# A change to a kernel

A Trainium2 kernel in raw Bass. Each change is traced through the code before it is run; then its result is given, and at the end why.

## The inputs

From the reference program:

~~~python
D_MODEL = 1024
BATCH = 1
SEQ = 256
DEPTH = 2
DEC_BATCH = 8
DEC_SEQ = 8
PAST_LEN = 2048
PAGE_SIZE = 128
A_HEADS = 8
A_HEAD_DIM = 64
A_WIDTH = A_HEADS * A_HEAD_DIM
DECAY_LORA = 64
AAA_LORA = 64
GATE_LORA = 128
A_PROJ = 3 * A_WIDTH + DECAY_LORA + AAA_LORA + GATE_LORA
B_BLOCKS = 8
B_WIDTH = 512
B_BLOCK = B_WIDTH // B_BLOCKS
CONV_W = 4
LRU_C = 8.0
C_HEADS = 4
C_KDIM = 128
C_VDIM = 128
C_KWIDTH = C_HEADS * C_KDIM
C_WIDTH = C_HEADS * C_VDIM
CHUNK = 64
N_IN = A_PROJ + 2 * B_WIDTH + 2 * C_KWIDTH + 2 * C_WIDTH + 3 * D_MODEL
D_FF = 2816
RMS_EPS = 1e-6
GN_EPS = 64e-5
kernel_name = 'hybrid_rwkv7_rglru_hgrn2_decode_step'
~~~

The reference program's inputs, by name, type and shape:

~~~text
x_prompt: float32 [1, 256, 1024]
x_sample: float32 [8, 8, 1024]
state_rwkv: float32 [2, 8, 8, 64, 64]
state_shift: float32 [2, 8, 1792]
state_lru: float32 [2, 8, 512]
state_conv: float32 [2, 8, 3, 512]
state_hgrn: float32 [2, 8, 4, 128, 128]
ffn1_pre_g: float32 [2, 1024]
ffn1_post_g: float32 [2, 1024]
ffn1_wg: float32 [2, 1024, 2816]
ffn1_wu: float32 [2, 1024, 2816]
ffn1_wd: float32 [2, 2816, 1024]
mix_pre_g: float32 [2, 1024]
mix_post_g: float32 [2, 1024]
w_in: float32 [2, 1024, 7936]
rwkv_mu: float32 [2, 1792]
rwkv_w0: float32 [2, 512]
rwkv_w2: float32 [2, 64, 512]
rwkv_a0: float32 [2, 512]
rwkv_a2: float32 [2, 64, 512]
rwkv_g2: float32 [2, 128, 512]
rwkv_k_k: float32 [2, 512]
rwkv_k_a: float32 [2, 512]
rwkv_r_k: float32 [2, 8, 64]
rwkv_ln_g: float32 [2, 512]
rwkv_ln_b: float32 [2, 512]
lru_conv_w: float32 [2, 4, 512]
lru_conv_b: float32 [2, 512]
lru_wa: float32 [2, 8, 64, 64]
lru_ba: float32 [2, 512]
lru_wx: float32 [2, 8, 64, 64]
lru_bx: float32 [2, 512]
lru_lam: float32 [2, 512]
hgrn_lb_logits: float32 [2, 512]
hgrn_norm_g: float32 [2, 512]
proj_a: float32 [2, 512, 1024]
proj_b: float32 [2, 512, 1024]
proj_c: float32 [2, 512, 1024]
w_out: float32 [2, 1024, 1024]
ffn2_pre_g: float32 [2, 1024]
ffn2_post_g: float32 [2, 1024]
ffn2_wg: float32 [2, 1024, 2816]
ffn2_wu: float32 [2, 1024, 2816]
ffn2_wd: float32 [2, 2816, 1024]
~~~

## The kernel

This version passes the check below. Parts that the changes do not touch are left out, as marked.

~~~python
from contextlib import ExitStack
import numpy as np
import concourse.bass as bass
from concourse import mybir
F32 = mybir.dt.float32
F32R = mybir.dt.float32r
U32 = mybir.dt.uint32
ALU = mybir.AluOpType
ACT = mybir.ActivationFunctionType
AX = mybir.AxisListType
P = 128
D = 1024
KD = D // P
L = 2
TP = 256
NB = 8
# ... lines 17 to 23 left out
BLK = 2048
# ... lines 25 to 27 left out
B_F1, B_A, B_B, B_C, B_G0, B_G1, B_PROJ, B_OUT, B_F2, NBLK = 0, 34, 42, 46, 54, 58, 66, 72, 76, 110
# ... lines 29 to 37 left out
NTURN = 2 * (B_G0 - B_B)
NLOAD = (NBLK - (B_G0 - B_B)) // 2
# ... lines 40 to 94 left out
def trunk(nc, xT, wstream, smallw, params, logits, consts, st_shift, st_rwkv, st_lru, st_conv, st_hgrn,
          yT, o_shift, o_rwkv, o_lru, o_conv, o_hgrn):
    ctx = ExitStack()
    with ctx:
# ... lines 99 to 107 left out
        split_store = nc.dram_tensor("split_store", (L * NTURN, P, 1024), F32).ap()
# ... lines 109 to 119 left out
        u, ulo = shared("u", KD, T, views=[("ulo", (KD * T,))])
# ... lines 121 to 146 left out
        ss2, wss = shared("ss2", 2, NB, CH, views=[("wss", (1024,))])
        ss, ssn = ss2[:, 0], ss2[:, 1]
        hs2, wha = shared("hs2", 2, NB, P, views=[("wha", (BLK,))])
        hs, hsn = hs2[:, 0], hs2[:, 1]
        shift_in = sb("shift_in", 14, NB)
        shift_out = sb("shift_out", 14, NB + 1)
        lru_in = sb("lru_in", 4, NB)
        lru_out = sb("lru_out", 4, NB + 1)
        conv_in = sb("conv_in", 4, NB, 3)
        conv_out = sb("conv_out", 4, NB + 1, 3)
        spc = sb("spc", 6, 4)
        ov, hfh, hfl, *whi, ovr = shared("ov", 64, T, views=[("hfh", (KF, T)), ("hfl", (KF, T)), ("whi0", (BLK,)), ("whi1", (BLK,))],
                                         whole=[("ovr", (64, T))])
        gs, h32 = ov[:, 60:62, :], ov[:, 62:64, :]
        gate, pbc, oa, lo = ov[:, 0:24, :], ov[:, 24:48, :], ov[:, 48:52, :], ov[:, 52:64, :]
        ob, oc = pbc[:, 0:4, :], pbc[:, 8:12, :]
        pa = gate[:, 0:14, :]
        logd, cum, cumm, kk0, kp, bb, gam, igam, gamm = (gate[:, 14 + i, :] for i in range(9))
        gate_in = gate[:, 23, :]
        xs, dd = pair[:, 0:3, :], pair[:, 3:6, :]
        kksq, rkr, nrm = (dd[:, i, :] for i in range(3))
        sqf = sq[:, :, :].rearrange("p a t -> p (a t)")
        hof = ho[:, :, :].rearrange("p a t -> p (a t)")
        def chunks(v):
            return v.rearrange("p (c s) -> p c s", c=NCH)
        abq = sqf.rearrange("p (c k s) -> p c k s", c=NCH, k=4)
        ao = [chunks(hof[:, 640 * i:640 * (i + 1)]) for i in range(2)]
        tinv, tinvt = chunks(hof[:, 1280:1920]), chunks(hof[:, 1920:2560])
        y_, ysq = (zs[:, :, :].rearrange("p c s -> p (c s)")[:, i * T:(i + 1) * T] for i in range(2))
        dev, sd = (ktok[:, :, :].rearrange("p c s -> p (c s)")[:, i * T:(i + 1) * T] for i in range(2))
        rsd = btok[:, :, :].rearrange("p c s -> p (c s)")[:, 0:T]
        def streams(v):
            return v.rearrange("p (b v) -> p b v", b=NB)
        ub = streams(zs[:, :, :].rearrange("p c s -> p (c s)")[:, 0:512])
        vb, tmpb = streams(hof[:, 0:512]), streams(hof[:, 640:1152])
        hq, hf, hk = xs[:, 0, :], xs[:, 1, :], xs[:, 2, :]
        pre, suf, gzs = dd[:, 0, :], dd[:, 1, :], dd[:, 2, :]
        qp, ks, att, sgq, sgf, sgz, osb, osq = (ho[:, i, :] for i in range(8))
        qps = qp, zs[:, :, :].rearrange("p c s -> p (c s)")[:, T:2 * T]
        kss = ks, ktok[:, :, :].rearrange("p c s -> p (c s)")[:, T:2 * T]
        vt3 = sqf[:, 0:384].rearrange("p (c v) -> p c v", c=3)
        kt3 = sqf[:, 384:768].rearrange("p (c v) -> p c v", c=3)
        hvb = streams(sqf[:, 768:1792])
        hst = sqf[:, 1792:2048].rearrange("p (b v) -> p b v", b=2)
        hv = ktok[:, :, :].rearrange("p c s -> p (c s)")[:, 0:T]
        hrt = zs[:, :, :].rearrange("p c s -> p (c s)")[:, 0:T]
        hrs = btok[:, :, :].rearrange("p c s -> p (c s)")[:, 0:T]
        XPW = 3 + TP + NB * (3 + TS)
        xp = pair[:, :, :].rearrange("p a t -> p (a t)")[:, 0:4 * XPW].rearrange("p (k n) -> p k n", k=4)
        xc, lr, li, la = gate[:, 8:12, :], sq[:, 4:8, :], ho[:, 0:4, :], ho[:, 4:8, :]
        lth, lb_, lge = lo[:, 0:4, :], lo[:, 4:8, :], lo[:, 8:12, :]
        merged = pbc[:, 12:20, :]
        wpc, wlt = (ovr[:, a:b, :].rearrange("p a t -> p (a t)") for a, b in ((24, 48), (60, 64)))
        branch_hi = [ovr[:, 52:56, :], ovr[:, 56:60, :], uh[:, 0:4, :]]
        branch_lo = [ovr[:, 48:52, :], ovr[:, 24:28, :], ovr[:, 32:36, :]]
        merged_hi, merged_lo = ovr[:, 24:32, :], ovr[:, 36:44, :]
        rooms = {"WA0": wha[:, 0:1024], "WA1": wha[:, 1024:2048], "WB0": whb[:, 0:1024], "WB1": whb[:, 1024:2048],
                 "U0": ulo[:, 0:1024], "U1": ulo[:, 1024:2048], "LO": wlt[:, 0:1024], "SS": wss[:, :],
                 "H0": whi[0][:, 0:1024], "H1": whi[0][:, 1024:2048]}
# ... lines 206 to 212 stand in the diff
            if h < H_A:
                return raw[j % 2][:, 0:KD * P].rearrange("p (k n) -> p k n", k=KD)
            if H_PROJ <= h < H_OUT:
                return raw[j % 2][:, :].rearrange("p (k n) -> p k n", k=4)[:, :, 256 * c:256 * c + 256]
            return raw[j % 2][:, :].rearrange("p (k n) -> p k n", k=KD)[:, :, P * c:P * c + P]
        def split_half(h):
            return [rooms[r].rearrange("p (k n) -> p k n", k=4 if H_PROJ <= h < H_OUT else KD) for r in HOMES[h]]
        dps = ctx.enter_context(nc.psum_tensor("dps", [P, 4, 512], F32))
        mx = ctx.enter_context(nc.psum_tensor("mx", [P, 4, 512], F32))
        mx01 = mx[:, 0:2, :].rearrange("p b n -> p (b n)")
        mx23 = mx[:, 2:4, :].rearrange("p b n -> p (b n)")
        names = """ones_loaded const_loaded lg_loaded prm_loaded prm_ready sw_loaded shift_loaded lru_loaded ss_loaded hs_loaded
        block_done full_done half_done half_hi half_lo branch_hi branch_lo merged_hi merged_lo x_new x_first uh_first u_first sq_ready sq_added sq_last first_done hi_ready lo_ready uh_ready sum_done rt_ready u_ready u_half u_full nh_ready nl_ready x_spilled x_back turn_done turn_hi presplit silu_ready h_ready
        lgexp_in lgexp_out zero_ready pa_ready lora_in_ready lora_act_ready lora_done lora_ready
        kk0_ready kksq_ready kn_done norm_ready rkr_ready rk_done rkv_ready cumm_ready gam_ready ve_ready
        e_ready abq_done abq_ready tok_done tok_ready ao_ready z_done z_ready tinv_done tinvt_done tinv_ready tinvt_ready
        p_done pn_ready u_done uc_ready s_done s_ready y_done ye_ready sp_done spn_ready sy_done su_done
        suc_ready sst_done ye4_ready yt_done yt_ready mean_done dev_ready devsq_ready var_done sd_ready oa_ready
        ss_stored ssn_ready shift_stored shift_out_ready
        xc_ready gelu_ready lg_done lgate_ready spln_ready lam_ready a_ready b2_ready bs_ready ob_ready
        lru_out_ready lru_stored
        hsig_ready hq_ready att_done qk_ready ht_done ht_ready hkt_ready hst1_done hst1_ready
        hb_ready hst_done o_done osq_ready om_done osd_ready oc_ready hs_stored hsn_ready
        merged_ready y_stored lru_free ss_free hs_free""".split()
        S = {n: sem(n) for n in names}
        x_loaded = [sem(f"x_loaded{j}") for j in range(4)]
        w_loaded = [sem("w_loaded0"), sem("w_loaded1")]
        pre_loaded, pre_hi, pre_lo, pre_stored, turn_loaded, low_loaded = (
            [sem(f"{n}{h}") for h in range(2)]
            for n in ("pre_loaded", "pre_hi", "pre_lo", "pre_stored", "turn_loaded", "low_loaded"))
        pair_free = [sem("pair_free0"), sem("pair_free1")]
        def pcol(name, i, n=1):
            a = PCOL[name]
            return prm[:, a + i:a + i + n] if isinstance(i, int) else prm[:, bass.ds(i + a, n)]
        def gain(l, name, i):
            a = PCOL[name] + i
            return prm_all[:, l, a:a + 1]
        def next_norm(l, f):
            if f == 0:
                return l, 1, "mix_pre_g"
            return (l + 1, 0, "ffn1_pre_g") if l < L - 1 else None
        def tiles_at(t, i, n):
            return t[:, i:i + n, :] if isinstance(i, int) else t[:, bass.ds(i, n), :]
        def tile_at(t, i):
            return t[:, i, :] if isinstance(i, int) else t[:, bass.ds(i, 1), :].rearrange("p a t -> p (a t)")
        def wait_block(eng, l, f, j):
            eng.wait_ge(S["block_done"], l * NFF + (j + (B_A * f + 3)))
        def wait_half(eng, l, h):
            eng.wait_ge(S["half_done"], l * NHALF + (h + 1))
        def wait_full(eng, l, j):
            eng.wait_ge(S["full_done"], l * (B_PROJ - B_G0) + (j - B_G0 + 1))
        def wait_turn(eng, l, g):
            eng.wait_ge(S["turn_done"], l * NTURN + (g + 1))
        def landed(l, pair):
            return (l * NLOAD + pair - ((B_G0 - B_B) // 2 if 2 * pair >= B_G0 else 0)) * 16 + 16
        block = ctx.enter_context(nc.Block())
        def product_at(li, c, n=1):
            if li == 1:
                return mx01[:, c * P:(c + n) * P]
            return mx[:, 1, c * P:(c + n) * P] if c < NCH - 1 else mx[:, 3, 0:P]
        @block.sync
        def _(sp):
            sp.dma_start(cst[:, 0:2 * P], consts[:, 0:2 * P]).then_inc(S["ones_loaded"], 16)
            for j in range(4):
                sp.dma_start(x[:, 2 * j:2 * j + 2, :], xT[:, 2 * j:2 * j + 2, :]).then_inc(x_loaded[j], 16)
            def load(l, i, b, s):
                sp.dma_start(raw[s][:, :], wstream[bass.ds(l * NBLK + i * 2 + (b + s), 1), :, :]
                             .rearrange("a p n -> (a p) n")).then_inc(w_loaded[s], 16)
            def raw_free(l, j):
                if j < B_A + 2:
                    sp.wait_ge(S["lo_ready"], l * NFF + (j + 1))
                elif j < B_B + 2 or j >= B_PROJ + 2:
                    sp.wait_ge(S["half_lo"], l * NHALF + (last_half(j - 2) + 1))
                else:
                    wait_full(sp, l, j - 2)
            for l in range(L):
                if l == 0:
                    for s in range(2):
                        load(0, 0, 0, s)
                    sp.dma_start(cst[:, 2 * P:NCONST], consts[:, 2 * P:NCONST]).then_inc(S["const_loaded"], 16)
                with sp.Fori(1 - l, B_A // 2) as i:
                    for s in range(2):
                        sp.wait_ge(S["lo_ready"], l * NFF + i * 2 + (s + 1))
                        load(l, i, 0, s)
                order = mixer_order()
                for j in range(B_A, B_B):
                    s = j % 2
                    raw_free(l, j)
                    load(l, 0, order[j - B_A] - s, s)
                    if j == B_A + 3:
                        sp.wait_ge(S["x_new"], l * 12 + 8)
                        sp.dma_start(yT, x[:, :, :]).then_inc(S["x_spilled"], 16)
                for g in range(NTURN):
                    if g < 2:
                        raw_free(l, B_B + g)
                    else:
                        wait_turn(sp, l, g - 2)
# ... lines 310 to 316 stand in the diff
                    if j < B_G0 + 2:
                        wait_turn(sp, l, NTURN - 2 + j - B_G0)
                    else:
                        raw_free(l, j)
                    load(l, 0, j - j % 2, j % 2)
                    if j == B_G0 + 1:
                        sp.wait_ge(S["x_spilled"], l * 16 + 16)
                        sp.dma_start(x[:, :, :], yT).then_inc(S["x_back"], 16)
                with sp.Fori(0, B_A // 2 - 1) as i:
                    for s in range(2):
                        sp.wait_ge(S["lo_ready"], l * NFF + i * 2 + (B_A + 2 + s + 1))
                        load(l, i, B_F2 + 2, s)
            for j in range(4):
                sp.wait_ge(S["x_new"], 3 * L * 4 + j + 1)
                sp.dma_start(yT[:, 2 * j:2 * j + 2, :], x[:, 2 * j:2 * j + 2, :]).then_inc(S["y_stored"], 16)
            sp.wait_ge(S["y_stored"], 64)
        @block.gpsimd
        def _(pool):
            pool.dma_start(prm_all[:, :, :], params.rearrange("l p n -> p l n")).then_inc(S["prm_loaded"], 16)
# ... lines 336 to 342 stand in the diff
            for l in range(L):
                pool.wait_ge(S["sum_done"], l * 6 + 1)
                pool.dma_start(sw[:, :, :], lay(smallw, l).rearrange("a p k n -> (a p) k n"))\
                    .then_inc(S["sw_loaded"], 16)
                pool.dma_start(shift_in[:, :, :], lay(st_shift, l).rearrange("a p k n -> (a p) k n"))\
                    .then_inc(S["shift_loaded"], 16)
                pool.dma_start(lru_in[:, :, :], lay(st_lru, l).rearrange("a p k n -> (a p) k n"))\
                    .then_inc(S["lru_loaded"], 16)
                pool.dma_start(conv_in[:, :, :, :].rearrange("p k b n -> p k (b n)"),
                               lay(st_conv, l).rearrange("a p k n -> (a p) k n")).then_inc(S["lru_loaded"], 16)
                order = mixer_order()[B_B - B_A:]
                for q in range(len(order) + 1):
                    for h in range(2):
# ... lines 356 to 369 stand in the diff
                                      pa[:, :, TP:T].rearrange("p k (b n) -> p k b n", b=NB)[:, :, :, TS - 1])\
                    .then_inc(S["shift_out_ready"], 1)
                pool.wait_ge(S["shift_out_ready"], l + 1)
                pool.dma_start(lay(o_shift, l).rearrange("a p k n -> (a p) k n"), shift_out[:, :, :])\
                    .then_inc(S["shift_stored"], 16)
                pool.wait_ge(S["shift_stored"], l * 16 + 16)
                for p in range(HP):
                    n = l * HP + p
                    pool.wait_ge(S["oa_ready"], n + 1)
                    pool.dma_start(ss[:, :, :], st_rwkv[bass.ds(n, 1)].rearrange("a p b v -> (a p) b v"))\
                        .then_inc(S["ss_loaded"], 16)
                    pool.wait_ge(S["ssn_ready"], n + 1)
                    pool.dma_start(o_rwkv[bass.ds(n, 1), :, 0:1, :].rearrange("a p b v -> (a p) (b v)"), st[:, 4, :])\
                        .then_inc(S["ss_stored"], 16)
                    pool.dma_start(o_rwkv[bass.ds(n, 1), :, 1:NB + 1, :].rearrange("a p b v -> (a p) b v"),
                                   ssn[:, :, :]).then_inc(S["ss_stored"], 16)
                    pool.wait_ge(S["ss_stored"], n * 32 + 32)
                    pool.sem_inc(S["ss_free"], 1)
                pool.wait_ge(S["lru_out_ready"], l + 1)
                pool.dma_start(lay(o_lru, l).rearrange("a p k n -> (a p) k n"), lru_out[:, :, :])\
                    .then_inc(S["lru_stored"], 16)
                pool.dma_start(lay(o_conv, l).rearrange("a p k n -> (a p) k n"),
                               conv_out[:, :, :, :].rearrange("p k b n -> p k (b n)")).then_inc(S["lru_stored"], 16)
                pool.wait_ge(S["lru_stored"], l * 32 + 32)
                pool.sem_inc(S["lru_free"], 1)
                for p in range(4):
                    n = l * 4 + p
                    pool.wait_ge(S["oc_ready"], n + 1)
                    pool.dma_start(hs[:, :, :], st_hgrn[bass.ds(n, 1)].rearrange("a p b v -> (a p) b v"))\
                        .then_inc(S["hs_loaded"], 16)
                    pool.wait_ge(S["hsn_ready"], n + 1)
                    pool.dma_start(o_hgrn[bass.ds(n, 1), :, 0:1, :].rearrange("a p b v -> (a p) (b v)"), hst[:, 1, :])\
                        .then_inc(S["hs_stored"], 16)
                    pool.dma_start(o_hgrn[bass.ds(n, 1), :, 1:NB + 1, :].rearrange("a p b v -> (a p) b v"),
                                   hsn[:, :, :]).then_inc(S["hs_stored"], 16)
                    pool.wait_ge(S["hs_stored"], n * 32 + 32)
                    pool.sem_inc(S["hs_free"], 1)
            pool.wait_ge(S["shift_stored"], 16 * L)
            pool.wait_ge(S["lru_stored"], 32 * L)
            pool.wait_ge(S["ss_stored"], 32 * HP * L)
            pool.wait_ge(S["hs_stored"], 32 * 4 * L)
        @block.tensor
        def _(pe):
            pe.sem_inc(S["block_done"], 2)
            pe.wait_ge(S["ones_loaded"], 16)
            def block_in(l, half, s):
                pe.wait_ge(w_loaded[s], landed(l, half))
            def pair_wait(l, qhalf, s):
                pe.wait_ge(pair_free[s], l * (NPAIR // 2) + qhalf + 1)
            def product(out, h, k, n0, src, first, last):
                wh, wl = split_half(h)
                hi, lo_ = src
                for i, (w, v) in enumerate(((wh, hi), (wh, lo_), (wl, hi))):
                    m = pe.matmul(out, w[:, k, n0:n0 + P], v[:, k, :], start=first and i == 0,
                                  stop=last and i == 2, skip_group_check=True)
                return m
            def low_rank_tiles(l):
                for h in range(H_A):
                    pe.wait_ge(S["half_lo"], l * NHALF + (h + 1))
# ... lines 429 to 468 left out
            def turn_pieces(l, p):
                done = [0]
                def some(n):
                    for i in range(done[0], done[0] + n):
# ... lines 473 to 476 left out
                        if i % 8 == 0:
                            pe.wait_ge(S["turn_hi"], l * NTURN + g + 1)
                            pe.wait_ge(low_loaded[g % 2], (l * (NTURN // 2) + g // 2) * 16 + 16)
# ... lines 480 to 515 left out
            def split_tiles(s, kt, hi, lo_, half, first=True, last=True, k0=0, norm=None, ends=None):
                wh, wl = (v[s][:, 0:kt * 256].rearrange("p (k n) -> p k n", k=kt) for v in (whi, wlo))
                order = [(c, k, 0) for c in range(2) for k in range(kt)]
                if norm:
                    order = [(c, k, 0) for k in range(2) for c in range(2)]
                    order += [(c, k, j) for j in range(1, 4) for c in range(2) for k in (2 * j, 2 * j + 1)]
                for c, k, j in order:
# ... lines 523 to 832 left out
                        if h == NHALF - 1 and k == 0:
                            added_sum(l, 3)
                        elif h == NHALF - 1 and k == KD - 1:
                            next_sum(l, 3)
                        m = product(dps[:, 2 * (j % 2) + c, 0:T], h, k, 0, (merged_hi, merged_lo), k == 0, k == KD - 1)
                    m.then_inc(S["half_done"], 1)
                post_sum(l, 3)
                ffn(l, B_F2, Q_F2, 1)
        @block.scalar
        def _(act):
            def fn(out, in_, f, **kw):
                return nc.scalar.activation(out, in_, f, **kw)
            act.wait_ge(S["zero_ready"], 4)
            def root(l, idx):
                act.wait_ge(S["sum_done"], l * 6 + (idx + 1))
                fn(rt[:, :], mx[:, 3, 0:T], ACT.Sqrt, scale=1.0 / D, bias=epst[:, 0:1]).then_inc(S["rt_ready"], 1)
            def high_input(l, name, j, ready=None):
                m = fn(uh[:, 2 * j, :], x[:, 2 * j, :], ACT.Copy, scale=gain(l, name, 2 * j))
                if j == 0:
                    m.then_inc(S["uh_first"], 1)
                if ready:
                    act.wait_ge(S["x_new"], ready)
                fn(uh[:, 2 * j + 1, :], x[:, 2 * j + 1, :], ACT.Copy, scale=gain(l, name, 2 * j + 1))\
                    .then_inc(S["uh_ready"], 1)
            def square(j):
                fn(u[:, 2 * j:2 * j + 2, :], x[:, 2 * j:2 * j + 2, :], ACT.Square).then_inc(S["sq_ready"], 1)
            def enter(l, n, name):
                act.wait_ge(S["x_first"], l * 3 + n)
                high_input(l, name, 0, l * 12 + (4 * n + 1))
                square(0)
                for j in range(1, 4):
                    act.wait_ge(S["x_new"], l * 12 + (4 * n + j + 1))
                    high_input(l, name, j)
                    square(j)
            def read_squared(l, s, k, name):
                src = dps[:, 2 * s:2 * s + 2, 0:T]
                fn(sq[:, k:k + 2, :], src, ACT.Square).then_inc(S["sq_ready"], 1)
                fn(ho[:, k, :], src[:, 0, :], ACT.Copy, scale=gain(l, name, k))
                fn(ho[:, k + 1, :], src[:, 1, :], ACT.Copy, scale=gain(l, name, k + 1)).then_inc(pair_free[s], 1)
            def read_last(l, c, name):
                src, k = dps[:, 2 + c, 0:T], KD - 2 + c
                fn(sq[:, k, :], src, ACT.Square).then_inc(S["sq_last" if c else "sq_ready"], 1)
                m = fn(ho[:, k, :], src, ACT.Copy, scale=gain(l, name, k))
                if c:
                    m.then_inc(pair_free[1], 1)
            def sqrt_table():
                fn(epst[:, 2:3], epst[:, 0:1], ACT.Sqrt)
            def split_hi(l, i, j, s, f):
                act.wait_ge(w_loaded[s], i * 16 + landed(l, ((B_F1, B_F2)[f] + j) // 2))
                wait_block(act, l, f, i * 2 + (j - 2))
                fn(whi[s][:, :], raw[s][:, :], ACT.Copy).then_inc(S["hi_ready"], 1)
            def read_pair(l, j, s, dst, f, n=2):
                if j < B_B:
                    wait_half(act, l, last_half(j))
                elif j < B_G0:
                    wait_turn(act, l, 2 * (j - B_B) + 1)
                else:
                    wait_full(act, l, j)
                return fn(dst, dps[:, 2 * s:2 * s + n, 0:T], f)
# ... lines 892 to 897 stand in the diff
                post = ("ffn1_post_g", "ffn2_post_g")[f]
                with act.Fori(0, KF // 2) as i:
                    split_hi(l, i, 2, 0, f)
                    act.wait_ge(pair_free[0], l * (NPAIR // 2) + i + (q // 2 + 2))
                    fn(gs[:, :, :], gs[:, :, :], ACT.Silu).then_inc(S["silu_ready"], 1)
                    if f == 0:
                        presplit_hi(l, i)
                    split_hi(l, i, 3, 1, f)
                sqrt_table()
                for j in range(11):
                    if j % 3 == 2:
                        wait_block(act, l, f, KF + j)
                        read_squared(l, j // 3 % 2, j // 3 * 2, post)
                    if j < 10:
                        split_hi(l, 0, KF + j + 2, j % 2, f)
                    if f == 0 and j == 1:
                        presplit_hi(l, KF // 2)
                if f == 0:
                    high(l, 0)
                    high(l, 1)
                elif l < L - 1:
                    split_hi(l + 1, 0, 0, 0, 0)
                act.wait_ge(S["first_done"], l * 2 + f + 1)
                read_last(l, 0, post)
                wait_block(act, l, f, KF + 11)
                read_last(l, 1, post)
                root(l, 4 * f + 1)
                if f == 0:
                    high(l, 2)
                elif l < L - 1:
                    split_hi(l + 1, 0, 1, 1, 0)
                if next_norm(l, f):
                    enter(*next_norm(l, f))
                    if f == 0:
                        high(l, 3)
                    root(next_norm(l, f)[0], 2 * next_norm(l, f)[1])
            def high(l, h):
                j, c = half_block(h)
# ... lines 936 to 942 stand in the diff
                    wait_block(act, l, 0, B_A - 1)
                elif h == H_PROJ:
                    act.wait_ge(S["lg_done"], l * 2 + 2)
                elif h == H_PROJ + 2:
                    act.wait_ge(S["hs_free"], l * 4 + 5)
                if 4 <= h < H_PROJ or h >= H_PROJ + 4:
                    wait_half(act, l, max(h - 4, 1))
                fn(split_half(h)[0], full_half(h), ACT.Copy).then_inc(S["half_hi"], 1)
            def key_square(n):
                act.wait_ge(S["kk0_ready"], n + 1)
                fn(kksq, kk0, ACT.Square).then_inc(S["kksq_ready"], 1)
            def key_norm(n):
                act.wait_ge(S["kn_done"], n + 1)
                fn(nrm, mx[:, 3, 0:T], ACT.Sqrt).then_inc(S["norm_ready"], 1)
            def decays(n):
                act.wait_ge(S["cumm_ready"], n + 1)
                fn(gam, cum, ACT.Exp)
                fn(igam, cum, ACT.Exp, scale=-1.0)
                fn(gamm, cumm, ACT.Exp).then_inc(S["gam_ready"], 1)
                for h in range(2):
                    r = slice(CH * h, CH * h + CH)
                    m = fn(E[r, 4, :, r], chunks(xs[r, 2, :]), ACT.Copy)
                m.then_inc(S["ve_ready"], 1)
            def read_turn(l, p, i):
                j, t = B_B + 3 * p + i, 8 + 4 * p + 2 * i if i < 2 else 2 * p
                read_pair(l, j, j % 2, pbc[:, t:t + 2, :], ACT.Copy).then_inc(pair_free[j % 2], 1)
            def turn_high(l, g):
                act.wait_ge(turn_loaded[g % 2], (l * (NTURN // 2) + g // 2) * 16 + 16)
                fn(parts[g % 2][:, 0:1024], raw[g % 2][:, 0:1024], ACT.Copy).then_inc(S["turn_hi"], 1)
            def rwkv_pair(l, p, more):
                n = l * HP + p
                act.wait_ge(S["tok_done"], n * 3 + 1)
                fn(btok[:, :, :], chunks(mx23[:, 0:640]), ACT.Copy).then_inc(S["tok_ready"], 1)
                act.wait_ge(S["tok_done"], n * 3 + 2)
                fn(ktok[:, :, :], chunks(mx01[:, 0:640]), ACT.Copy).then_inc(S["tok_ready"], 1)
                act.wait_ge(S["tok_done"], n * 3 + 3)
                fn(vtok[:, :, :], chunks(mx[:, 2, 0:T]), ACT.Copy).then_inc(S["tok_ready"], 1)
                if p:
                    turn_high(l, 6 * p + 1)
                for li in range(1, 6):
                    nch = NCH if li <= 2 else NCH - 1
                    act.wait_ge(S["z_done"], n * 6 + (li + 1))
                    fn(zs[:, 0:nch, :], mx01[:, 0:nch * P].rearrange("p (c s) -> p c s", c=nch), ACT.Copy)\
                        .then_inc(S["z_ready"], 1)
                    if li == 4:
                        read_turn(l, p, 0)
                    if li == 3:
                        if more:
                            key_square(n + 1)
                        turn_high(l, 6 * p + 2)
                    if li == 4 and more:
                        key_norm(n + 1)
                if more:
                    decays(n + 1)
                turn_high(l, 6 * p + 3)
                turn_high(l, 6 * p + 4)
                read_turn(l, p, 1)
                turn_high(l, 6 * p + 5)
                act.wait_ge(S["yt_done"], n + 1)
                fn(y_, mx[:, 3, 0:T], ACT.Copy).then_inc(S["yt_ready"], 1)
# ... lines 1003 to 1155 left out
        def _(dve):
            def tt(out, a, b, op):
                return nc.vector.tensor_tensor(out, a, b, op)
# ... lines 1159 to 1178 left out
            tt(lgt[:, 2, :], lg[:, 0, :], lg[:, 1, :], ALU.max)
            fence()
            for i in range(L):
                m = tt(lgt[:, i, :], lg[:, i, :], lgt[:, 2, :], ALU.subtract)
            m.then_inc(S["lgexp_in"], 1)
            def lower_bounds():
                dve.wait_ge(S["lgexp_out"], 1)
                tt(lgt[:, 0, :], lgt[:, 2, :], lgt[:, 3, :], ALU.add)
# ... lines 1187 to 1194 left out
            def low_half(l, h):
                hi, lo_ = split_half(h)
                dve.wait_ge(S["half_hi"], l * NHALF + (h + 1))
                if h == 4:
                    dve.wait_ge(S["ss_free"], l * HP + 1)
                elif h == H_PROJ + 1:
                    dve.wait_ge(S["ss_free"], (l + 1) * HP + 1)
                elif h == H_PROJ + 2:
                    wait_full(dve, l, B_PROJ - 1)
                tt(lo_, full_half(h), hi.bitcast(F32), ALU.subtract).then_inc(S["half_lo"], 1)
            def scale(l, idx):
                dve.wait_ge(S["rt_ready"], l * 6 + (idx + 1))
                nc.vector.reciprocal(rs[:, :], rt[:, :])
                fence()
            def times_scale(out, in_):
                return mul(out, in_, rs[:, :].unsqueeze(1).to_broadcast([P, 2, T]))
            def low_input(l, n, name, j, rest=None):
                def low(k):
                    return stt(ul[:, k, :], x[:, k, :], gain(l, name, k), uh[:, k, :].bitcast(F32), ALU.mult, ALU.subtract)
                if j == 0:
                    dve.wait_ge(S["uh_first"], l * 3 + (n + 1))
                    low(0).then_inc(S["u_first"], 1)
                    if rest:
                        rest()
                    dve.wait_ge(S["uh_ready"], l * 12 + (4 * n + 1))
                else:
                    dve.wait_ge(S["uh_ready"], l * 12 + (4 * n + j + 1))
                    low(2 * j)
                low(2 * j + 1).then_inc(S["u_ready"], 1)
            def add_squares(l, idx, j):
                dve.wait_ge(S["sq_ready"], l * 24 + (4 * idx + j + 1))
                m = tt(sq[:, 2 * j, :], sq[:, 2 * j, :], sq[:, 2 * j + 1, :], ALU.add)
                if j:
                    fence()
                    m = tt(sq[:, 0, :], sq[:, 0, :], sq[:, 2 * j, :], ALU.add)
                if j == 2:
                    m.then_inc(S["sq_added"], 1)
            def border(l, idx, step, following):
                def scaled(j):
                    k = slice(2 * j, 2 * j + 2)
                    times_scale(ho[:, k, :], ho[:, k, :])
                    fence()
                def renew(k):
                    return stt(x[:, k, :], ho[:, k, :], step, x[:, k, :], ALU.mult, ALU.add)
                scale(l, idx)
                for k in range(2):
                    mul(ho[:, k, :], ho[:, k, :], rs[:, :])
                    fence()
                    renew(k).then_inc(S["x_new" if k else "x_first"], 1)
                for j in range(4):
                    if j == 0 and following:
                        low_input(*following, j, lambda: scaled(1))
                    else:
                        if j < 3:
                            scaled(j + 1)
                        if following:
                            low_input(*following, j)
                    if j < 3:
                        renew(slice(2 * j + 2, 2 * j + 4)).then_inc(S["x_new"], 1)
            def split_lo(l, f, i, j, s):
                dve.wait_ge(S["hi_ready"], l * NFF + i * 2 + (B_A * f + j + 1))
                tt(wlo[s][:, :], raw[s][:, :], whi[s][:, :].bitcast(F32), ALU.subtract).then_inc(S["lo_ready"], 1)
# ... lines 1257 to 1263 stand in the diff
                scale(l, 4 * f)
                with dve.Fori(0, KF // 2) as i:
                    wait_block(dve, l, f, i * 2)
                    times_scale(gs[:, :, :], dps[:, 0:2, 0:T]).then_inc(pair_free[0], 1)
                    split_lo(l, f, i, 2, 0)
                    if f == 0:
                        presplit_lo(l, i)
                    dve.wait_ge(S["silu_ready"], l * 22 + i + (11 * f + 1))
                    wait_block(dve, l, f, i * 2 + 1)
                    mul(h32, dps[:, 2:4, 0:T], gs[:, :, :]).then_inc(pair_free[1], 1)
                    fence()
                    times_scale(h32, h32)
                    fence()
                    nc.vector.tensor_copy(tiles_at(hfh, i * 2, 2), h32)
                    fence()
                    tt(tiles_at(hfl, i * 2, 2), h32, tiles_at(hfh, i * 2, 2).bitcast(F32), ALU.subtract)
                    dve.drain().then_inc(S["h_ready"], 1)
                    split_lo(l, f, i, 3, 1)
                if l == f == 0:
                    lower_bounds()
                for j in range(2, 12):
                    split_lo(l, f, 0, KF + j, j % 2)
                    if f == 0 and j == 3:
                        presplit_lo(l, KF // 2)
                    if j in (4, 7, 10):
                        add_squares(l, 4 * f + 1, j // 3 - 1)
                if f == 0:
                    low_half(l, 0)
                    low_half(l, 1)
                elif l < L - 1:
                    split_lo(l + 1, 0, 0, 0, 0)
                border(l, 4 * f + 1, 0.5, next_norm(l, f))
            def token_shift(l, src, k0, nk, strided, parts=(0, 1)):
                mu0 = PCOL["rwkv_mu"]
                if strided is None:
                    s, sh, mu = src[:, k0:k0 + nk, :], shift_in[:, k0:k0 + nk, :], prm[:, mu0 + k0:mu0 + k0 + nk]
                else:
                    s = src[:, 0:12, :].rearrange("p (i j) t -> p i j t", i=3)[:, :, bass.ds(strided, 1), :]\
                        .rearrange("p i j t -> p i (j t)")
                    sh = shift_in[:, 0:12, :].rearrange("p (i j) t -> p i j t", i=3)[:, :, bass.ds(strided, 1), :]\
                        .rearrange("p i j t -> p i (j t)")
                    mu = prm[:, mu0:mu0 + 12].rearrange("p (i j) -> p i j", i=3)[:, :, bass.ds(strided, 1)]\
                        .rearrange("p i j -> p (i j)")
                d = dd[:, 0:nk, :]
                ds_, sd_ = (v[:, :, TP:T].rearrange("p i (b t) -> p i b t", b=NB) for v in (d, s))
                if 0 in parts:
                    tt(d[:, :, 1:TP], s[:, :, 0:TP - 1], s[:, :, 1:TP], ALU.subtract)
                    ts(d[:, :, 0:1], s[:, :, 0:1], -1.0, ALU.mult)
                    for i in range(nk):
                        tt(ds_[:, i, :, 1:TS], sd_[:, i, :, 0:TS - 1], sd_[:, i, :, 1:TS], ALU.subtract)
                        tt(ds_[:, i, :, 0], sh[:, i, :], sd_[:, i, :, 0], ALU.subtract)
                    fence()
                if 1 not in parts:
                    return None
                mul(d, d, mu.unsqueeze(2).to_broadcast([P, nk, T]))
                fence()
                return tt(xs[:, 0:nk, :], d, s, ALU.add)
            def half(kind, h, a, b):
                r = slice(CH * h, CH * h + CH)
                return mul(E[r, kind, :, r], chunks(a[r, :]), chunks(b[r, :]))
            r_, k_, v_ = (xs[:, i, :] for i in range(3))
            def prepare(l, p, step):
# ... lines 1326 to 1333 left out
                elif step == 2:
                    ts(logd, tile_at(lo, p), -EM05, ALU.mult)
                    ts(bb, a_, 1.0, ALU.subtract, pcol("rwkv_k_a", p), ALU.mult)
# ... lines 1337 to 1340 left out
                elif step == 3:
                    tt(cumm, cum, logd, ALU.subtract).then_inc(S["cumm_ready"], 1)
# ... lines 1343 to 1364 left out
            def rwkv_pair(l, p, more):
# ... lines 1366 to 1378 left out
                tt(tinvt, identb, ao[0], ALU.subtract)
                level_part(1).then_inc(S["ao_ready"], 1)
                dve.wait_ge(S["z_done"], n * 6 + 1)
                tt(tinv, identb, chunks(mx01[:, 0:640]), ALU.subtract).then_inc(S["tinv_ready"], 1)
                if more:
                    prepare(l, p + 1, 0)
                for li in range(1, 6):
# ... lines 1386 to 1404 left out
                    if nt:
                        dve.wait_ge(S["tinv_done"], n * 4 + li)
                        tt(tinv[:, 0:nt, :], tinv[:, 0:nt, :], chunks_of(mx23[:, 0:nt * P]), ALU.subtract)\
# ... lines 1408 to 1410 left out
                    m = tt(tinvt[:, 0:first, :], tinvt[:, 0:first, :], chunks_of(product_at(li, 0, first)), ALU.subtract)
                    if first < nch:
                        m = tt(tinvt[:, first, :], tinvt[:, first, :], product_at(li, first), ALU.subtract)
                    m.then_inc(S["tinvt_ready"], 1)
                dve.wait_ge(S["ss_free"], n + 1)
# ... lines 1416 to 1448 left out
                stt(pn[:, :], mx[:, 1, 0:CH], -1.0, ps1[:, :], ALU.mult, ALU.subtract).then_inc(S["spn_ready"], 1)
# ... lines 1450 to 1460 left out
                for h in range(2):
                    r = slice(CH * h, CH * h + CH)
                    m = tt(YE[r, NCH - 1, r], mx[r, 3, 0:CH], ps1[r, :], ALU.add)
                m.then_inc(S["ye4_ready"], 1)
                dve.wait_ge(S["sst_done"], n + 1)
                tt(ssn[:, :, :], ss[:, :, :], streams(mx[:, 0, :]), ALU.add)
# ... lines 1467 to 1486 left out
                tt(dev, dev, tile_at(oa, p), ALU.add)
# ... lines 1488 to 1516 left out
            def rglru(l):
                dve.wait_ge(S["lru_free"], l + 1)
# ... lines 1519 to 1535 left out
                tt(lbs, lbs, h0, ALU.add)
# ... lines 1537 to 1550 left out
            def low_branch(l, br):
                src = (oa, ob, oc)[br]
                dve.wait_ge(S["branch_hi"], l * 3 + (br + 1))
                tt(branch_lo[br], src[:, :, :], branch_hi[br].bitcast(F32), ALU.subtract).then_inc(S["branch_lo"], 1)
            def hgrn_head(l, p):
# ... lines 1556 to 1599 left out
                dve.wait_ge(S["hs_free"], n + 1)
# ... lines 1601 to 1612 left out
                tt(hsn[:, :, :], hsn[:, :, :], streams(mx01), ALU.add).then_inc(S["hsn_ready"], 1)
# ... lines 1614 to 1622 left out
            for l in range(L):
# ... lines 1624 to 1654 left out
                tt(spc[:, 3, :], spc[:, 3, :], spc[:, 2, :], ALU.add)
# ... lines 1656 to 1664 left out
                def low_normed(a, b):
                    dve.wait_ge(S["nh_ready"], l * 2 + 1 + a // 4)
                    for k in range(a, b):
                        m = tt(nl[k], u[:, k, :], nh[:, k, :].bitcast(F32), ALU.subtract)
# ... lines 1669 to 1703 left out
                def low_merged(i):
                    k = slice(2 * i, 2 * i + 2)
                    dve.wait_ge(S["merged_hi"], l * 4 + (i + 1))
                    tt(merged_lo[:, k, :], merged[:, k, :], merged_hi[:, k, :].bitcast(F32), ALU.subtract)\
# ... lines 1708 to 1710 left out
                for h in range(H_PROJ, H_OUT):
# ... lines 1712 to 1717 left out
                    if br:
                        fence()
                        m = tt(merged[:, k, :], merged[:, k, :], xs[:, 0:2, :], ALU.add)
# ... lines 1721 to 1764 left out
def kernel(**inputs):
    import concourse.bacc as _bacc
    from concourse.bass_utils import run_bass_kernel_spmd as _run
    I = {k: np.asarray(v) for k, v in inputs.items()}
# ... lines 1769 to 1784 left out
    arrays = {"wstream": np.stack(blocks)}
# ... lines 1786 to 1824 left out
~~~

## The check

Each version is built for the chip and then run in the instruction-level simulator with its race detector on. The run must end, and the outputs must be finite and agree with the reference within bounds. A version can fail by a data race, a semaphore race, a deadlock, NaN or inf, wrong values, a read of memory that it has not written, or a refusal by the build. The simulator fills memory that was never written with NaN and refuses most reads of bytes that still belong to an earlier tile.

## Change 1, to the kernel above

~~~diff
--- before.py
+++ after.py
@@ -206,7 +206,7 @@
         for i in range(6):
             rooms[f"P{i}"] = wpc[:, 1024 * i:1024 * i + 1024]
         uflat = u[:, :, :].rearrange("p a t -> p (a t)")
-        pre_raw, pre_low, pre_high = ([v[:, 1024 * h:1024 * h + 1024] for h in range(2)] for v in (uflat, ulo, wha))
+        pre_raw, pre_high = ([v[:, 1024 * h:1024 * h + 1024] for h in range(2)] for v in (uflat, wha))
         nl = [wha[:, T * k:T * k + T] for k in range(6)] + [ovr[:, 0, :], ovr[:, 4, :]]
         def full_half(h):
             j, c = half_block(h)
@@ -310,7 +310,7 @@
                     sp.dma_start(raw[g % 2][:, 0:1024],
                                  wstream[l * NBLK + order[B_B - B_A + g // 2], :, 1024 * (g % 2):1024 * (g % 2) + 1024])\
                         .then_inc(turn_loaded[g % 2], 16)
-                    sp.wait_ge(S["presplit"], l * NTURN + g + 1)
+                    sp.wait_ge(S["presplit"], l * NTURN + g + 2)
                     sp.dma_start(parts[g % 2][:, 1024:2048].bitcast(F32), split_store[l * NTURN + g, :, :])\
                         .then_inc(low_loaded[g % 2], 16)
                 for j in range(B_G0, B_F2 + 2):
@@ -336,7 +336,7 @@
             pool.dma_start(lg[:, :, :], logits).then_inc(S["lg_loaded"], 16)
             nc.gpsimd.memset(E[:, :, :, :], 0.0).then_inc(S["zero_ready"], 1)
             nc.gpsimd.memset(YE[:, :, :], 0.0).then_inc(S["zero_ready"], 1)
-            for free in ("lru_free", "ss_free", "hs_free"):
+            for free in ("lru_free", "ss_free", "hs_free", "presplit"):
                 pool.sem_inc(S[free], 1)
             def lay(t, l):
                 return t[bass.ds(l, 1)]
@@ -356,14 +356,15 @@
                         g = l * NTURN + 2 * (q - 1) + h
                         if q:
                             pool.wait_ge(pre_lo[h], l * len(order) + q)
-                            pool.dma_start(split_store[g, :, :], pre_low[h].bitcast(F32)).then_inc(pre_stored[h], 16)
+                        if q < len(order):
+                            pool.dma_start(pre_raw[h], wstream[l * NBLK + order[q], :, 1024 * h:1024 * h + 1024])\
+                                .then_inc(pre_loaded[h], 16)
+                        if q:
+                            pool.dma_start(split_store[g, :, :], pre_high[h].bitcast(F32)).then_inc(pre_stored[h], 16)
                     for h in range(2):
                         if q:
                             pool.wait_ge(pre_stored[h], (l * len(order) + q) * 16)
                             pool.sem_inc(S["presplit"], 1)
-                        if q < len(order):
-                            pool.dma_start(pre_raw[h], wstream[l * NBLK + order[q], :, 1024 * h:1024 * h + 1024])\
-                                .then_inc(pre_loaded[h], 16)
                 pool.wait_ge(S["pa_ready"], l + 1)
                 nc.gpsimd.tensor_copy(shift_out[:, :, 0:1], pa[:, :, TP - 1:TP])
                 nc.gpsimd.tensor_copy(shift_out[:, :, 1:NB + 1],
@@ -892,6 +893,7 @@
             def presplit_hi(l, i):
                 for h in range(2):
                     act.wait_ge(pre_loaded[h], l * (NTURN * 8) + 16 + i * 16)
+                    act.wait_ge(S["presplit"], l * NTURN + 1 + i * 2)
                     fn(pre_high[h], pre_raw[h], ACT.Copy).then_inc(pre_hi[h], 1)
             def ffn(l, b, f):
                 q = (Q_F1, Q_F2)[f]
@@ -936,7 +938,7 @@
                 if c == 0:
                     act.wait_ge(w_loaded[j % 2], landed(l, j // 2))
                 if h == 0:
-                    act.wait_ge(S["presplit"], l * NTURN + NTURN)
+                    act.wait_ge(S["presplit"], l * NTURN + NTURN + 1)
                 elif h == 1:
                     wait_block(act, l, 0, B_A - 2)
                 elif h == 2:
@@ -1257,7 +1259,7 @@
             def presplit_lo(l, i):
                 for h in range(2):
                     dve.wait_ge(pre_hi[h], l * (NTURN // 2) + 1 + i)
-                    tt(pre_low[h], pre_raw[h], pre_high[h].bitcast(F32), ALU.subtract).then_inc(pre_lo[h], 1)
+                    tt(pre_high[h], pre_raw[h], pre_high[h].bitcast(F32), ALU.subtract).then_inc(pre_lo[h], 1)
             def ffn(l, b, f):
                 q = (Q_F1, Q_F2)[f]
                 split_lo(l, f, 0, 1, 1)
~~~

### Trace

**Step 1. The hunks in order.**
1. The name `pre_low` (view `ulo` of `u`) is dropped. `pre_raw` (`uflat`) and `pre_high` (`wha`) remain.
2. The SP wait on `presplit` before the load of `split_store[l*NTURN+g]` rises from `g + 1` to `g + 2`.
3. Pool adds one initial increment to `presplit`.
4. Pool's load into `pre_raw[h]` moves directly behind the `pre_lo[h]` wait. The store to `split_store[g]` follows it and now reads `pre_high[h]`. Semaphores `pre_loaded`, `pre_stored` and `presplit` are touched.
5. ACT `presplit_hi` gains a wait on `presplit` of `l*NTURN + 1 + 2i`.
6. The ACT wait in `high(l, 0)` rises by one.
7. DVE `presplit_lo` writes its difference in place into `pre_high[h]`.

**Step 2. Constants.** `NTURN = 2 * (58 - 42) ` would use `B_G1`; the line uses `B_G0 - B_B = 54 - 42 = 12`, so `NTURN = 24` and `len(order) = 12`. With `D_FF / 128 = 22` for `KF`, `presplit_hi` runs for i = 0..10 in the loop and once for i = 11. That makes 12 calls, matching q = 0..11 loads.

**Step 3. Counting `presplit`.** Pool increments it once at the start, then twice for each q ≥ 1, each time after `pool.wait_ge(pre_stored[h], (l * len(order) + q) * 16)`. In layer 0, trip q leaves the value at 1 + 2q, and q = 12 leaves 25. Layer 1 starts at 25 and ends at 49.
- SP: the store of `split_store[g]` with g = 2(q−1)+h is followed by the increment that makes the value 1 + g + 1 = g + 2. For g = 0 that is 2, for g = 11 it is 13, for g = 23 it is 25. The new wait `l*NTURN + g + 2` is exact, and in layer 1 g = 23 asks for 49, which is reached.
- `high(l, 0)` asks for 25 and 49, the value after both final stores. This matters more than before, because `rooms` hand out `wha[:, 0:2048]` and the stores now read it. The wait covers those reads.
- All increments come from one sequencer in program order, each after the initial one behind a wait for a full 16, so a given value has one meaning.

**Step 4. Does ACT overwrite `pre_high[h]` while the store reads it?** `presplit_hi(l, i)` writes `pre_high[h]` after `presplit >= 24l + 1 + 2i`. The previous reader is the store in trip q = i. The value 1 + 2i is reached after both stores of that trip. For i = 0 the wait is 1, the initial increment. For i = 1 it is 3, for i = 5 it is 11, for i = 11 it is 23. In layer 1, i = 0 asks for 25, already met by `high(0, 0)`. The added line closes this hazard for both halves.

**Step 5. Does the moved load overwrite `pre_raw[h]` too early?** In trip q it follows `pool.wait_ge(pre_lo[h], l * len(order) + q)`. That increment sits on the DVE subtract of round q−1, which read `pre_raw[h]`. The subtract waited for `pre_hi[h]`, raised by the ACT copy that also read `pre_raw[h]`. Both readers are complete. At q = 0 the load follows only `sum_done >= 6l + 1`, as it did in the old position, where no wait applied at q = 0 either. The load writes `u` and the store reads `wha`, so the two DMAs in flight share no bytes and use separate semaphores. Nothing races here.

**Step 6. Is there a cycle?** ACT round i needs the loads and stores of trip i. Those need `pre_lo[h] >= i`, from DVE round i−1, which needs `pre_hi[h] >= i`, from ACT round i−1. The chain only points backwards. Within round i−1 ACT does both halves after one satisfied `presplit` value, and the h = 1 load of trip i−1 was issued before Pool's `pre_stored` waits. The chain unwinds to q = 0, so no deadlock forms.

**Step 7. The in-place subtract.** `tt(pre_high[h], pre_raw[h], pre_high[h].bitcast(F32), ALU.subtract)` has output equal to its second input, element for element. The Trainium skill's page "VectorE: DVE Perf Modes" ties the overlap danger to the two-port modes and states that `tensor_tensor` cannot enter them. Both inputs start at partition 0. The value stored is raw minus its rounded high part.

**Step 8. What dtype do the writes have?** The definition of `shared` is left out. The printed uses show that its views are the matmul-side names: `ulo` and `wha` feed `rooms`, and both were read through `.bitcast(F32)`. So `pre_high` is a rounding view like `pre_low`, and the DVE output passes through the same kind of view as before. The low parts reaching `split_store` are the same numbers. ACT's copy into `pre_high` and the DMA's `bitcast(F32)` source keep their earlier forms.

**Step 9. Who writes the bytes before each new read?** The store reads `pre_high[h]` under the name `wha`, written by the DVE subtract and ordered by `pre_lo[h]`. In the old code `pre_low[h]` was `ulo[:, 1024h:...]`, the same bytes of `u` as `pre_raw[h]`, so the subtract overwrote the raw data and the next load had to follow the store. Now `u` keeps the raw data after round 11. Later users of `ulo` through `"U0"` and `"U1"` are written by `low_half` or `high` before `product` reads them. `HOMES` is left out, so which halves land there is not visible.

**Step 10. Which orderings on `u` were lost?** The old stores read `u`, the new ones do not, so the hazards on `u` shrink to the loads and the two engine reads. The last load (q = 11) is awaited by ACT at `pre_loaded`. The last DVE read precedes `pre_lo`, the store, and `presplit = 25`, which `high(l, 0)` awaits before `enter` runs `square` into `u`. `low_half(l, 0)` follows `half_hi`. That ordering stands.

**Step 11. Which new hazards arise on `wha`?** `wha` aliases `hs2`. Its first write in layer l is the ACT copy at i = 0, at the same place in ACT's stream as before, with one extra wait. Later writers of these bytes are `high`, `low_half`, `low_normed` through `nl`, and Pool's load into `hs`. The first is behind `presplit`. `low_half` waits for `half_hi`, raised after that wait. `low_normed` comes later on DVE than `low_half(l, 0)`, whose wait already included the final stores. Pool's `hs` load follows Pool's own `pre_stored` waits. All printed writers come after the last store.

**Step 12. Neighbours and build.** The added ACT wait has the form of the `pre_loaded` wait beside it, an integer plus a multiple of the loop register `i`. The extra `sem_inc` uses an existing semaphore. No memory is added. The initial increment is issued before Pool's `sum_done` wait and is needed only at ACT's first round.

**Step 13. Forecast.** All three waits on `presplit` agree with the shifted count, no cycle appears, and the stored values are unchanged. The riskiest new access is ACT's overwrite of `pre_high[h]` against the store that reads it, closed by `act.wait_ge(S["presplit"], l * NTURN + 1 + i * 2)`. A remaining risk is a further user of `presplit` or `pre_low` in lines left out, which cannot be checked. The version is expected to pass.

Verdict before the run: it passes the check (chance of passing: 82 in 100).

### Result

The version passed the check. It also gave the right result on a Trainium2 chip.

## Why change 1 passed

A near version failed with a data race:

~~~text
RaceCondition: Single-core race (core 0)
READ(ulo) without proper synchronization with prior op WRITE(u) that updates pre_loaded0 to 32, but this READ only waited on pre_loaded0 >= 16. Both are SDMA packets (numbered per (queue, engine) ring, over the whole run, in the order their producers registered them): prior is packets on SWDGE queue 0 (qPoolDynamic) engines 0,1,2,3,4,5,6,7,8,9,10,11,12,13,14,15 (#8 on engine 0); current is packets on SWDGE queue 0 (qPoolDynamic) engines 0,1,2,3,4,5,6,7,8,9,10,11,12,13,14,15 (#9 on engine 0): same ring (engine 0), but no packet from #8 up to (not including) #9 carries DMB, and a bit on the late [cut]
[cut]
~~~

From that version to this one:

~~~diff
--- before.py
+++ after.py
@@ -207,5 +207,5 @@
             rooms[f"P{i}"] = wpc[:, 1024 * i:1024 * i + 1024]
         uflat = u[:, :, :].rearrange("p a t -> p (a t)")
-        pre_raw, pre_low, pre_high = ([v[:, 1024 * h:1024 * h + 1024] for h in range(2)] for v in (uflat, ulo, wha))
+        pre_raw, pre_high = ([v[:, 1024 * h:1024 * h + 1024] for h in range(2)] for v in (uflat, wha))
         nl = [wha[:, T * k:T * k + T] for k in range(6)] + [ovr[:, 0, :], ovr[:, 4, :]]
         def full_half(h):
@@ -311,5 +311,5 @@
                                  wstream[l * NBLK + order[B_B - B_A + g // 2], :, 1024 * (g % 2):1024 * (g % 2) + 1024])\
                         .then_inc(turn_loaded[g % 2], 16)
-                    sp.wait_ge(S["presplit"], l * NTURN + g + 1)
+                    sp.wait_ge(S["presplit"], l * NTURN + g + 2)
                     sp.dma_start(parts[g % 2][:, 1024:2048].bitcast(F32), split_store[l * NTURN + g, :, :])\
                         .then_inc(low_loaded[g % 2], 16)
@@ -337,5 +337,5 @@
             nc.gpsimd.memset(E[:, :, :, :], 0.0).then_inc(S["zero_ready"], 1)
             nc.gpsimd.memset(YE[:, :, :], 0.0).then_inc(S["zero_ready"], 1)
-            for free in ("lru_free", "ss_free", "hs_free"):
+            for free in ("lru_free", "ss_free", "hs_free", "presplit"):
                 pool.sem_inc(S[free], 1)
             def lay(t, l):
@@ -361,5 +361,5 @@
                                 .then_inc(pre_loaded[h], 16)
                         if q:
-                            pool.dma_start(split_store[g, :, :], pre_low[h].bitcast(F32)).then_inc(pre_stored[h], 16)
+                            pool.dma_start(split_store[g, :, :], pre_high[h].bitcast(F32)).then_inc(pre_stored[h], 16)
                     for h in range(2):
                         if q:
@@ -894,4 +894,5 @@
                 for h in range(2):
                     act.wait_ge(pre_loaded[h], l * (NTURN * 8) + 16 + i * 16)
+                    act.wait_ge(S["presplit"], l * NTURN + 1 + i * 2)
                     fn(pre_high[h], pre_raw[h], ACT.Copy).then_inc(pre_hi[h], 1)
             def ffn(l, b, f):
@@ -938,5 +939,5 @@
                     act.wait_ge(w_loaded[j % 2], landed(l, j // 2))
                 if h == 0:
-                    act.wait_ge(S["presplit"], l * NTURN + NTURN)
+                    act.wait_ge(S["presplit"], l * NTURN + NTURN + 1)
                 elif h == 1:
                     wait_block(act, l, 0, B_A - 2)
@@ -1259,6 +1260,5 @@
                 for h in range(2):
                     dve.wait_ge(pre_hi[h], l * (NTURN // 2) + 1 + i)
-                    dve.wait_ge(S["presplit"], l * NTURN + i * 2)
-                    tt(pre_low[h], pre_raw[h], pre_high[h].bitcast(F32), ALU.subtract).then_inc(pre_lo[h], 1)
+                    tt(pre_high[h], pre_raw[h], pre_high[h].bitcast(F32), ALU.subtract).then_inc(pre_lo[h], 1)
             def ffn(l, b, f):
                 q = (Q_F1, Q_F2)[f]
~~~

The riskiest edit is the early reload. In trip q, Pool now issues `pool.dma_start(pre_raw[h], ...)` directly behind the `pre_lo[h]` wait and before the store to `split_store[g]`, with no wait between the two DMAs. It holds because the store reads `pre_high[h]`, a view of `wha`, while the load writes `uflat`, so they share no bytes.

The near version stored `pre_low[h]`, which is `ulo[:, 1024 * h:1024 * h + 1024]`, the same bytes of `u`. Its message names that pair: `READ(ulo)` against the `WRITE(u)` that takes `pre_loaded0` to 32, the h = 0 load of trip q = 1, with only `pre_loaded0 >= 16` awaited. Rule, from the Trainium skill, "DMA: Bandwidth & Descriptors": a shared queue does not order a DMA that reads bytes after an earlier DMA that writes them; wait for the earlier DMA's full completion semaphore before issuing the read. The message agrees. In the original kernel the load stood behind `pool.wait_ge(pre_stored[h], ...)`, which protected those bytes.

The subtract now writes `pre_high[h]` in place, so ACT's copy of round i must follow the stores of trip i. `act.wait_ge(S["presplit"], l * NTURN + 1 + i * 2)` does that. With the initial increment the count is 1 + 2i after both stores: 3 at i = 1, 23 at i = 11. The waits at `g + 2` and `NTURN + 1` shift by that same one. A version lacking only the ACT wait is not shown.

The trace in hindsight. Steps 4, 5 and 9 decided it: load and store on disjoint bytes, `ulo` aliasing `u`, and the ACT wait at 1 + 2i.

Step 2 is not false in "`NTURN = 2 * (58 - 42) ` would use `B_G1`", since `B_G1` is 58, but that is only a detour; its result, 24, is right. Step 9 cannot be checked in "written by `low_half` or `high` before `product` reads them", since it rests on the left-out `HOMES`. Step 11's list of later writers of `wha` omits the printed DVE write to `hsn`, the second half of `hs2`, in `hgrn_head`. Step 12's "needed only at ACT's first round" holds only as "not before", since every wait on `presplit` counts the initial increment. No count fails: 2, 13, 25, 49 and 1, 3, 11, 23 recount correctly.

Step 8 rested on the left-out `shared`, and `KF = 22` in step 2 was derived, not printed. The pass settles step 13's doubt about further users of `presplit` or `pre_low`. For step 8 it shows that the outputs stay within bounds, not that the stored low parts are the same numbers.

To carry over. When a DMA load is moved ahead of a store on the same queue, resolve both operands through their aliased views to bytes, since the shared queue does not order the store's read after the load's write. When the store's source moves to another buffer, find that buffer's next writer and recount every wait on the semaphore that follows the store.
